# A change to a kernel

A Trainium2 kernel in raw Bass. Each change is traced through the code before it is run; then its result is given, and at the end why.

## The inputs

From the reference program:

~~~python
D_MODEL = 1024
BATCH = 1
SEQ = 512
DEPTH = 1
D_MIX = D_MODEL
D_A = D_MIX // 2
D_B = D_MIX - D_A
HEAD_A = 64
G_A = D_A // HEAD_A
HEAD_B = 64
H_B = D_B // HEAD_B
CHUNK = 128
DECAY_RANK = 64
ICLR_RANK = 64
LN_EPS = 1e-5
GN_EPS = 64e-5
ALPHA = (2 * DEPTH) ** 0.25
BETA = (8 * DEPTH) ** -0.25
N_COLS_A = 3 * D_A
N_COLS_B = 4 * D_B + DECAY_RANK + ICLR_RANK
N_COLS = N_COLS_A + N_COLS_B
DEPTH_2 = 2
CTX_LEN = 256
GRID_W = 64
N_MIXERS = 3
E_BRANCH = 2 * D_MODEL
MLA_HEADS = D_MODEL // 64
MLA_NOPE = 128
MLA_ROPE = 64
MLA_V = 128
MLA_WIDTH = MLA_HEADS * MLA_V
MLA_Q_RANK = D_MODEL // 4
MLA_KV_RANK = D_MODEL // 8
MLA_SPLITS = (MLA_Q_RANK, MLA_Q_RANK + MLA_KV_RANK, MLA_Q_RANK + MLA_KV_RANK + MLA_ROPE)
MLA_IN = MLA_Q_RANK + MLA_KV_RANK + MLA_ROPE + MLA_WIDTH
ROPE_BASE = 10000.0
Q_BLOCK = 128
S5_GROUP = 16
S5_GROUPS = E_BRANCH // S5_GROUP
S5_STATE = 64
S5_CHUNK = 128
DT_MIN = 0.001
DT_MAX = 0.1
CONV_WIDTH = 31
CONV_PAD = CONV_WIDTH // 2
def setup_inputs(seed=0):
    out = dict(first_inputs(seed))
    for name, value in second_inputs(seed + 1).items():
        if name != "x":
            out[name + "_2"] = value
    return out
def setup_inputs(seed=0):
    import zlib
    import numpy as np
    out = dict(_drawn_inputs(seed))
    spreads = {}
    factors = {'b_ada': 3.985,
     'ln_v_g': 8.0,
     'ln_v_b': 8.0,
     'b_spatial': 3.405,
     'w_up': 3.04,
     'k_k': 5.125,
     'k_a': 3.3,
     'gn_g': 7.695,
     'gn_b': 8.0,
     'ln_b': 2.761,
     'c_2': 2.767,
     'ctx_2': 8.0,
     'c_ctx_2': 8.0,
     'b_mod_2': 8.0,
     'mla_w_in_2': 2.946,
     'mla_q_norm_2': 8.0,
     'mla_kv_norm_2': 8.0,
     'mla_w_uq_2': 8.0,
     'mla_w_uk_2': 8.0,
     'mla_w_uv_2': 3.115,
     'mla_w_out_2': 3.155,
     's5_w_in_2': 4.412,
     's5_lam_re_2': 64.0,
     's5_lam_im_2': 64.0,
     's5_log_dt_2': 64.0,
     's5_b_re_2': 64.0,
     's5_b_im_2': 64.0,
     's5_c_re_2': 64.0,
     's5_c_im_2': 64.0,
     's5_d_2': 4.871,
     's5_w_glu_2': 4.421,
     's5_b_glu_2': 51.104,
     's5_w_out_2': 4.358}
    for name, (base, spread) in spreads.items():
        noise = np.random.default_rng([zlib.crc32(name.encode()), seed]).standard_normal(out[name].shape)
        drawn = base * np.exp(spread * noise) if base else spread * noise
        out[name] = __import__('jax').numpy.asarray(drawn.astype(out[name].dtype))
    for name, factor in factors.items():
        out[name] = (out[name] * factor).astype(out[name].dtype)
    return out
~~~

## The kernel

This version passes the check below. Parts that the changes do not touch are left out, as marked.

~~~python
import math
from contextlib import ExitStack
import numpy as np
import concourse.bass as bass
from concourse import mybir
ALU = mybir.AluOpType
ACT = mybir.ActivationFunctionType
AX = mybir.AxisListType
F32 = mybir.dt.float32
F32R = mybir.dt.float32r
P = 128
BANK = 512
D = 1024
KD = D // P
T = 512
CTX = 256
TC = T + CTX
# ... lines 18 to 31 left out
HEADS = 16
Q_RANK, KV_RANK, ROPE = 256, 128, 64
E_BRANCH = 2048
KE = E_BRANCH // P
SOFTMAX_SCALE = (128 + 64) ** -0.5
GROUPS, STATE, GS = 128, 64, 16
PAIRS = GROUPS // 2
STEP = 8
C_LAT, C_CTX = T // STEP, CTX // STEP
C_ALL = C_CTX + C_LAT
TILE_PAIRS = PAIRS // KE
TPD = 2 * TILE_PAIRS
QUADS = GROUPS // 4
TILE_QUADS = QUADS // KE
N_C_POW, N_B_POW, N_TABLE, N_B = 2 * TPD * (STEP + 1) * GS, 2 * TPD * STEP * GS, 2 * TPD * C_ALL, 2 * TPD * GS
# ... lines 47 to 133 left out
    def up(self, *step):
        self.value += 1
        if step:
            self.mark(*step)
        return self.value
def build(nc, io, known):
# ... lines 140 to 143 left out
    with memory:
        psum = memory.enter_context(nc.psum_tensor("psum", [P, 8, BANK], F32))
        pe_done = memory.enter_context(nc.semaphore("pe_done"))
        act_done = memory.enter_context(nc.semaphore("act_done"))
        dve_done = memory.enter_context(nc.semaphore("dve_done"))
# ... lines 149 to 151 left out
        pe_count, act_count = Count("pe", steps), Count("act", steps)
        dve_count, pool_count = Count("dve", steps), Count("pool", steps)
        def at(*step):
            who, count = known.get(step, ("pe", 1))
            return done[who], count
# ... lines 157 to 188 left out
        def sb(stack, name, shape):
            return stack.enter_context(nc.sbuf_tensor(name, [P] + shape, F32))
# ... lines 191 to 230 left out
        def slot_split(key):
            return ring_split[:, slot_of[key] % RING, :]
# ... lines 233 to 237 left out
        def bank(n, a=0, b=BANK):
# ... lines 239 to 368 left out
        def phase_end(engine, count, phase, mark=True):
# ... lines 370 to 376 left out
        def rounded(ap):
            return ap.bitcast(F32R)
        def split_weights(name, buffers, keys, halves=(0, 1)):
# ... lines 380 to 386 left out
            def act_part(act, u):
# ... lines 388 to 390 left out
                nc.scalar.activation(rounded(buffer(u, 0)), source(u), ACT.Copy).then_inc(act_done, 1)
                act.wait_ge(act_done, act_count.up(name, "rounded", u))
            def dve_part(dve, u):
                dve.wait_ge(*at(name, "rounded", u))
                nc.vector.tensor_tensor(rounded(buffer(u, 1)), source(u), buffer(u, 0), ALU.subtract).then_inc(dve_done, 1)
# ... lines 396 to 398 left out
            def pool_part(pool, u):
                pool.wait_ge(*at(name, "rounded", u))
                nc.gpsimd.tensor_tensor(rounded(buffer(u, 1)), source(u), buffer(u, 0), ALU.subtract).then_inc(pool_done, 1)
# ... lines 402 to 417 left out
        def split_act(act, name, split, source, k):
            nc.scalar.activation(rounded(split[:, 0, k, :]), source[:, k, :], ACT.Copy).then_inc(act_done, 1)
            act.wait_ge(act_done, act_count.up(name, "rounded", k))
        def split_dve(dve, name, split, source, k):
            dve.wait_ge(*at(name, "rounded", k))
            nc.vector.tensor_tensor(rounded(split[:, 1, k, :]), source[:, k, :], split[:, 0, k, :],
                                    ALU.subtract).then_inc(dve_done, 1)
# ... lines 425 to 489 left out
        def v_w_act(act, half):
            for j in range(4):
# ... lines 492 to 495 left out
                nc.scalar.activation(rounded(v_w_part(j, half, 0)), v_w_source(j, half), ACT.Copy).then_inc(act_done, 1)
                act_count.up("v_w", "rounded", j, half)
        def v_w_pool(pool):
            for half in range(2):
                for j in (0, 1):
                    pool.wait_ge(*at("v_w", "rounded", j, half))
                    nc.gpsimd.tensor_tensor(rounded(v_w_part(j, half, 1)), v_w_source(j, half), v_w_part(j, half, 0),
                                            ALU.subtract).then_inc(pool_done, 1)
# ... lines 504 to 506 left out
        def v_w_dve(dve, half):
            for j in (2, 3):
                dve.wait_ge(*at("v_w", "rounded", j, half))
                nc.vector.tensor_tensor(rounded(v_w_part(j, half, 1)), v_w_source(j, half), v_w_part(j, half, 0),
                                        ALU.subtract).then_inc(dve_done, 1)
# ... lines 512 to 550 left out
        up = sb(first, "up", [D_B])
# ... lines 552 to 622 left out
        def shift_dve(dve, p):
# ... lines 624 to 626 left out
            nc.vector.tensor_tensor(diff[:, :], before, now, ALU.subtract).then_inc(dve_done, 1)
# ... lines 628 to 632 left out
        def gmlp_norm(dve):
# ... lines 634 to 640 left out
            nc.vector.tensor_tensor(v3, v3, along(vstat[:, 1, :], HEAD), ALU.subtract).then_inc(dve_done, 1)
# ... lines 642 to 684 left out
        def v_gelu_act(act, tt):
            act.wait_ge(*at("in", "mm", tt))
# ... lines 687 to 690 left out
        def project_one(act, job, m):
            b = 1 + job % 5
            act.wait_ge(*at("in", "mm", job))
# ... lines 694 to 700 left out
            else:
# ... lines 702 to 706 left out
                nc.scalar.activation(prev[:, p % 2, 1:T + 1], bank(b), ACT.Copy).then_inc(act_done, 1)
# ... lines 708 to 729 left out
        def mixing_dve(dve, q):
            dve.wait_ge(*at("in", "mm", 3))
# ... lines 732 to 783 left out
        def two_banks(b, a):
            return psum[:, b:b + 2, a:a + TT * CHUNK].rearrange("p o (t c) -> p o t c", t=TT)
# ... lines 786 to 886 left out
        def prep_tm_act(act, q, tt):
# ... lines 888 to 890 left out
            nc.scalar.activation(tms[q % 2][:, tt, :, :], bank(6 + tt % 2).rearrange("p (n c) -> p n c", n=4),
                                 ACT.Copy).then_inc(act_done, 1)
# ... lines 893 to 899 left out
        def prep_decays_dve(dve, q):
            nc.vector.tensor_tensor(a_cm[:, :], g_cm[:, :], be_cm[:, :], ALU.subtract).then_inc(dve_done, 1)
            dve_count.up()
            g3 = g_cm[:, :].rearrange("p (c t) -> p c t", t=CHUNK)
            nc.vector.tensor_tensor(ke_cm[:, :].rearrange("p (c t) -> p c t", t=CHUNK),
                                    g3[:, :, CHUNK - 1:CHUNK].broadcast_to([P, NCHUNK, CHUNK]), g3,
                                    ALU.subtract).then_inc(dve_done, 1)
# ... lines 907 to 968 left out
        def product_pe(b, a, lhs, rhs):
            for c in range(NCHUNK):
                tt, odd = divmod(c, 2)
                cs = slice(c * CHUNK, (c + 1) * CHUNK)
                for e in range(2):
                    ins = nc.tensor.matmul(psum[half(odd), b + e, a + tt * CHUNK:a + (tt + 1) * CHUNK], lhs[half(e), cs], rhs[half(e), cs],
# ... lines 975 to 982 left out
        def turns(b, a, lhs, rhs):
            for tt in range(TT):
                for odd in range(2):
                    ins = nc.tensor.matmul(psum[half(odd), b, a + tt * CHUNK:a + (tt + 1) * CHUNK], lhs(half(odd), tt), rhs(half(odd), tt),
# ... lines 987 to 1015 left out
        def w_pe_(pe, q):
            for e in range(2):
# ... lines 1018 to 1020 left out
                for tt in range(TT):
                    for part in range(2):
                        for odd in range(2):
                            h = half(odd)
                            src = tms[q % 2][h, tt, 0, half(e)] if part == 0 else UA[h, 1, tt, :]
                            ins = nc.tensor.matmul(psum[h, 2 + e, tt * P + part * HEAD:tt * P + (part + 1) * HEAD], ZZ[h, 1, tt, :], src,
# ... lines 1027 to 1029 left out
        def chunk_maps_pe(pe, q):
# ... lines 1031 to 1033 left out
            for tt in range(TT):
                for odd in range(2):
                    h = half(odd)
                    for e in range(2):
                        ins = nc.tensor.matmul(psum[half(e), odd, tt * CHUNK:(tt + 1) * CHUNK], unit["W", e][h, tt, 0:HEAD],
# ... lines 1039 to 1041 left out
            for tt in range(TT):
                for odd in range(2):
                    h = half(odd)
                    for e in range(2):
                        nc.tensor.matmul(psum[half(e), 2 + odd, tt * HEAD:(tt + 1) * HEAD], unit["W", e][h, tt, 0:HEAD],
                                         tm[h, tt, 1, half(e)], start=True, stop=True)
                for part in range(2):
                    for odd in range(2):
                        h = half(odd)
                        for e in range(2):
                            lhs, rhs = ((tm[h, tt, 1, half(e)], unit["W", e][h, tt, HEAD:P]),
                                        (tm[h, tt, 2, half(e)], tm[h, tt, 3, half(e)]))[part]
                            ins = nc.tensor.matmul(psum[half(e), 2 + odd, 256 + tt * HEAD:256 + (tt + 1) * HEAD], lhs, rhs,
# ... lines 1055 to 1057 left out
        def at_act(act, q):
            for e in range(2):
                act.wait_ge(*at("rw", q, "products"))
                nc.scalar.activation(unit["AT", e][:, :, :], tt4(Y(e)), ACT.Copy).then_inc(act_done, 1)
                act_count.up("rw", q, "AT_copied", e)
        def u_act_(act, q, level):
            for e in range(2):
                act.wait_ge(*at("rw", q, ("U", level), e))
                if level == 2:
                    nc.scalar.activation(unit["UA", e][:, :, :, :], bank(2 + e).rearrange("p (a t c) -> p a t c", a=2, t=TT),
                                         ACT.Copy).then_inc(act_done, 1)
                else:
                    nc.scalar.activation(unit["UA", e][:, 0, :, :], tt4(Y(e)), ACT.Copy).then_inc(act_done, 1)
                act.wait_ge(act_done, act_count.up("rw", q, ("U_copied", level), e))
        def w_act_(act, q):
            for e in range(2):
                act.wait_ge(*at("rw", q, "W", e))
                nc.scalar.activation(unit["W", e][:, :, :], tt4(Y(e, 0, BANK)), ACT.Copy).then_inc(act_done, 1)
                act_count.up("rw", q, "W_copied", e)
        def inject_act(act, q):
            act.wait_ge(*at("rw", q, "carry"))
            nc.scalar.activation(chunks_by_parity(inject[:, :, :]), two_banks(2, 256), ACT.Copy).then_inc(act_done, 1)
# ... lines 1080 to 1139 left out
        def state_pe(pe, q, c):
# ... lines 1141 to 1146 left out
            for e in range(2):
                ins = nc.tensor.matmul(psum[half(e), 4, c * HEAD:(c + 1) * HEAD], carry[half(e), c, :], state_at(half(e), c),
# ... lines 1149 to 1156 left out
        def y_pe_(pe, q, last_batch):
# ... lines 1158 to 1160 left out
            for tt in range(TT):
                for part in range(2):
                    for odd in range(2):
                        h = half(odd)
                        for e in range(2):
                            lhs, rhs = ((unit["W", e][h, tt, HEAD:P], unit["RBT", e][h, q % 2, tt, :]),
                                        (tm[h, tt, 3, half(e)], unit["RKT", e][h, q % 2, tt, :]))[part]
                            ins = nc.tensor.matmul(psum[half(e), 4 + odd, tt * CHUNK:(tt + 1) * CHUNK], lhs, rhs,
# ... lines 1169 to 1171 left out
            for c in range(1, NCHUNK):
                tt, odd = divmod(c, 2)
                for e in range(2):
                    ins = nc.tensor.matmul(psum[half(e), 4 + odd, tt * CHUNK:(tt + 1) * CHUNK], state_at(half(e), c),
# ... lines 1176 to 1179 left out
        def y_act_(act, q):
            act.wait_ge(*at("rw", q, "y"))
            nc.scalar.activation(by_parity(rkvg[:, q, :]), two_banks(4, 0), ACT.Copy).then_inc(act_done, 1)
# ... lines 1183 to 1240 left out
        def vec_copy_act(act, n):
            act.wait_ge(*at("vec", n, "rows"))
            nc.scalar.activation(vec_row[:, n % 4, :], vec_bank(n, 0, P), ACT.Copy).then_inc(act_done, 1)
# ... lines 1244 to 1529 left out
        ln1 = LayerNorm("ln1", xT, T, sq, stat, lambda k: col("ln_g", k), lambda k: col("ln_b", k), eps[:, 0:1], 7, 6)
        o1.close()
        first.close()
        def both(b):
            return flat((b + 1) * BANK - CTX, (b + 1) * BANK + T)
        def parts_of(b):
            return [(flat((b + 1) * BANK - CTX, (b + 1) * BANK), 0, CTX), (flat((b + 1) * BANK, (b + 1) * BANK + T), CTX, T)]
# ... lines 1537 to 1543 stand in the diff
        early_part = lambda a, n: early[:, a:a + n]
        ml = ExitStack()
        gate2 = sb(ml, "gate2", [KE, TC])
        at_qn = ExitStack()
        table_made = sb(at_qn, "table_made", [4, N_TABLE])
        at_qn.close()
        qn = sb(ml, "qn", [2, TC])
        at_ckv = ExitStack()
        ckv_low = sb(at_ckv, "ckv_low", [TC])
        at_ckv.close()
        ckv = sb(ml, "ckv", [TC])
        ckv_tm = sb(ml, "ckv_tm", [6, P])
        kr = sb(ml, "kr", [TC])
        q_nope = sb(ml, "q_nope", [TC])
        at_q_abs = ExitStack()
        q_abs_low = sb(at_q_abs, "q_abs_low", [2, TC])
        at_q_abs.close()
        q_abs = sb(ml, "q_abs", [2, TC])
        q_pos = sb(ml, "q_pos", [2, T])
        o_lat = sb(ml, "o_lat", [TC])
        prob0 = sb(ml, "prob0", [TC])
        area = sb(ml, "area", [2 * N_C_POW])
        power = sb(ml, "power", [2, NPD, STEP + 1])
        b_factor = sb(ml, "b_factor", [2, NPD])
        turn8 = sb(ml, "turn8", [NPD])
        dve_tmp = sb(ml, "dve_tmp", [2 * PAIRS // KE * (STEP + 1) * GS])
        at_ctxT = ExitStack()
        ctx_high = sb(at_ctxT, "ctx_high", [KD, CTX])
        at_ctxT.close()
        ctxT = sb(ml, "ctxT", [KD, CTX])
# ... lines 1574 to 1582 stand in the diff
        pt_lat = area[:, TC + 2 * CTX:TC + 2 * CTX + 6 * T].rearrange("p (k t) -> p k t", k=6)
        c_pow_out = [area[:, i * N_C_POW:(i + 1) * N_C_POW] for i in range(2)]
        c_in = [q_pos[:, 1, i * N_B:(i + 1) * N_B] for i in range(2)]
        b_pow_out = [area[:, i * N_B_POW:(i + 1) * N_B_POW] for i in range(2)]
        b_bar_in = [area[:, 2 * N_B_POW + i * N_B:2 * N_B_POW + (i + 1) * N_B] for i in range(2)]
        h2_flat = early_part(0, KD * TC)
        angle_out = [h2_flat[:, i * TPD * C_ALL:(i + 1) * TPD * C_ALL] for i in range(2)]
# ... lines 1590 to 1596 left out
        ckv_parts = (const_split[:, len(MASKS) * P:len(MASKS) * P + TC], ckv_low)
        c_late_out = xT[:, :, :].rearrange("p k t -> p (k t)")[:, 2 * TC:2 * TC + N_C_POW]
        c_late_part = ctxT[:, :, :].rearrange("p k t -> p (k t)")[:, 0:N_C_POW // 2]
# ... lines 1600 to 1604 left out
        def h2_dve(dve, k):
            dve.wait_ge(*at("ln1", "out", k))
            nc.vector.tensor_scalar(h2[:, k, CTX:TC], xT[:, k, :], mods[0][:, KD + k, 1:2], mods[0][:, k, 1:2],
# ... lines 1608 to 1624 left out
        def mla_in_ctx_pe(pe, m):
            need_slot(pe, ("mla_in", m))
            o, a, n = parts_of(2 * (m % 3))[0]
            for k in range(KD):
                if m == 0:
                    pe.wait_ge(*at("h2_ctx", k))
                nc.tensor.matmul(o, tile_w(("mla_in", m), k), h2[:, k, a:a + n], start=(k == 0), stop=(k == KD - 1))
        def ln1_pe(pe):
# ... lines 1633 to 1641 left out
            for k in range(KD):
                pe.wait_ge(*at("h2", k))
                for m in range(CTX_AHEAD):
                    o, a, n = parts_of(2 * (m % 3))[1]
                    ins = nc.tensor.matmul(o, tile_w(("mla_in", m), k), h2[:, k, a:a + n], start=(k == 0), stop=(k == KD - 1))
                    if k == KD - 1:
                        ins.then_inc(pe_done, 1)
                        pe_count.up("mla_in", "mm", m)
                        pe_count.mark("free", slot_of[("mla_in", m)])
# ... lines 1651 to 1654 left out
        def h2_part(part, k, a, n):
            if part == 1:
                return rounded(h2_low[:, k, a:a + n])
            return rounded(ctx_high[:, k, :] if a == 0 else x_high[:, k, :])
        def h2_high_ctx_act(act):
            act.wait_ge(*at("h2_ctx", KD - 1))
            nc.scalar.activation(rounded(ctx_high[:, :, :]), h2[:, :, 0:CTX], ACT.Copy).then_inc(act_done, 1)
            act_count.up("h2_high_ctx")
        def h2_high_act(act, k):
            act.wait_ge(x_kept, 16 * KD)
            act.wait_ge(*at("h2", k))
            nc.scalar.activation(rounded(x_high[:, k, :]), h2[:, k, CTX:TC], ACT.Copy).then_inc(act_done, 1)
            act_count.up("h2_high", k)
        def h2_low_dve(dve, k):
# ... lines 1669 to 1671 left out
            for high_part, a, n in ((ctx_high, 0, CTX), (x_high, CTX, T)):
                nc.vector.tensor_tensor(rounded(h2_low[:, k, a:a + n]), h2[:, k, a:a + n], high_part[:, k, :], ALU.subtract).then_inc(dve_done, 1)
                dve_count.up("h2_low", k)
        def mla_w_act(act, m):
            if m >= 20:
                return
            need_slot(act, ("mla_in", m))
            act.wait_ge(*at("free", slot_of[("mla_in_high", m)] - RING))
            nc.scalar.activation(rounded(slot_split(("mla_in_high", m))), slot(("mla_in", m)), ACT.Copy).then_inc(act_done, 1)
            act_count.up("mla_w", "rounded", m)
        def mla_w_dve(dve, m):
            dve.wait_ge(*at("mla_w", "rounded", m))
            nc.vector.tensor_tensor(rounded(slot_split(("mla_in", m))), slot(("mla_in", m)), slot_split(("mla_in_high", m)),
                                    ALU.subtract).then_inc(dve_done, 1)
            dve_count.up("mla_w", "rest", m)
        def mla_in_pe(pe):
            for m in range(CTX_AHEAD, 20):
                b = 2 * (m % 3)
                pe.wait_ge(*at("mla_w", "rest", m))
                pe.wait_ge(*at("mla_in", "evac", m - 3))
                for k in range(KD):
                    if m == CTX_AHEAD:
                        pe.wait_ge(*at("h2_low", k))
                    for w, x in ((0, 0), (0, 1), (1, 0)):
                        weights = rounded(slot_split(("mla_in", m) if w else ("mla_in_high", m))[:, k * P:(k + 1) * P])
# ... lines 1697 to 1700 left out
                pe_count.up("mla_in", "mm", m)
                pe_count.mark("free", slot_of[("mla_in", m)])
# ... lines 1703 to 1753 left out
        def s5_ts(dve, o, a, x, y, op0, op1=None):
            if op1 is None:
# ... lines 1756 to 1759 left out
        def s5_rest_of_turn_dve(dve, angle, turns):
            s5_ts(dve, turns, angle, 1 / (2 * math.pi), MAGIC, ALU.mult, ALU.add)
            s5_ts(dve, turns, turns, MAGIC, None, ALU.subtract)
# ... lines 1763 to 1781 left out
        def s5_factor_dve(dve):
# ... lines 1783 to 1801 left out
            s5_tt(dve, temp[2], temp[2], temp[3], ALU.subtract)
# ... lines 1803 to 1813 left out
        def s5_powers_dve(dve, w):
# ... lines 1815 to 1819 left out
            s5_tt(dve, power[:, 0, :, w + 1:2 * w + 1], x, y, ALU.subtract)
# ... lines 1821 to 1849 left out
        def c_pow_dve(dve, m, step):
# ... lines 1851 to 1868 left out
            if step < STEPS_C_POW - 1:
                o, a, b, op = ((part, ci, pi, ALU.mult), (re, cr, pr, ALU.mult), (re, re, part, ALU.subtract),
# ... lines 1871 to 1873 left out
            else:
                nc.vector.scalar_tensor_tensor(out=im, in0=im, scalar=-1.0, in1=part, op0=ALU.mult,
                                               op1=ALU.subtract).then_inc(dve_done, 1)
# ... lines 1877 to 1881 left out
        def b_bar_pool(pool, j):
# ... lines 1883 to 1893 left out
            for ri, op in ((0, ALU.subtract), (1, ALU.add)):
# ... lines 1895 to 1902 left out
        def angle_pool(pool, m):
# ... lines 1904 to 1915 left out
            nc.gpsimd.tensor_scalar(whole, whole, MAGIC, None, ALU.subtract).then_inc(pool_done, 1)
            pool.wait_ge(pool_done, pool_count.up())
            nc.gpsimd.tensor_tensor(turns, turns, whole, ALU.subtract).then_inc(pool_done, 1)
# ... lines 1919 to 1938 left out
        def tables_pool(pool):
            pool.wait_ge(*at("s5", "parameters"))
            pool.wait_ge(*at("mla_in", "mm", 19))
# ... lines 1942 to 1981 left out
        def b_pow_last_dve(dve, d, step):
# ... lines 1983 to 1999 left out
            elif step == 2:
                tt(re, re, im, ALU.subtract)
# ... lines 2002 to 2006 left out
        def b_pow_dve(dve, m):
# ... lines 2008 to 2022 left out
            tt(o_re, o_re, part, ALU.subtract)
# ... lines 2024 to 2026 left out
        def mla_in_act(act):
# ... lines 2028 to 2031 left out
            for m in range(20):
                act.wait_ge(*at("mla_in", "mm", m))
                src = both(2 * (m % 3))
                if m < 2:
                    nc.scalar.activation(qn[:, m, :], src, ACT.Copy).then_inc(act_done, 1)
                    act.wait_ge(act_done, act_count.up("mla_in", "evac", m))
                elif m == 2:
                    nc.scalar.activation(ckv[:, :], src, ACT.Copy).then_inc(act_done, 1)
                    act.wait_ge(act_done, act_count.up("mla_in", "evac", m))
                elif m == 3:
                    nc.scalar.activation(q_nope[:, :], src, ACT.Copy).then_inc(act_done, 1)
                    act.wait_ge(act_done, act_count.up("mla_in", "evac", m))
                    nc.scalar.activation(sq3[:, 0, :], ckv[:, :], ACT.Square).then_inc(act_done, 1)
                    act.wait_ge(act_done, act_count.up("kv_sq"))
                    nc.scalar.activation(sq3[:, 1, :], qn[:, 0, :], ACT.Square).then_inc(act_done, 1)
                    act.wait_ge(act_done, act_count.up("q_sq", 0))
                    nc.scalar.activation(h2q, qn[:, 1, :], ACT.Square).then_inc(act_done, 1)
                    act.wait_ge(act_done, act_count.up("q_sq", 1))
                else:
                    nc.scalar.activation(gate2[:, m - 4, :], src, ACT.Silu).then_inc(act_done, 1)
                    act.wait_ge(act_done, act_count.up("mla_in", "evac", m))
# ... lines 2053 to 2062 left out
                if m == 14:
                    act.wait_ge(*at("ckv_normed"))
                    nc.scalar.activation(rounded(ckv_parts[0]), ckv[:, :], ACT.Copy).then_inc(act_done, 1)
                    act.wait_ge(act_done, act_count.up("ckv_high"))
        C_STEPS_BEHIND = {6: 5, 7: 5, 8: 6, 9: 6, 10: 5, 11: 2, 12: 1, 13: 5, 14: 5, 15: 5, 16: 5, 17: 3, 18: 4, 19: 3}
        def mla_in_dve(dve):
# ... lines 2069 to 2080 left out
            for m in range(CTX_AHEAD + 3, 20):
                mla_w_dve(dve, m)
                if m == 10:
                    dve.wait_ge(*at("mla_in", "evac", 3))
                    v.tensor_tensor(q_pos[:, 0, :], q_nope[:, CTX:TC], rope, ALU.mult).then_inc(dve_done, 1)
# ... lines 2086 to 2097 left out
                if m == 12:
# ... lines 2099 to 2101 left out
                    for i in range(2):
                        v.scalar_tensor_tensor(out=qn[:, i, :], in0=qn[:, i, :], scalar=col("q_norm", i), in1=o_lat[:, :],
                                               op0=ALU.mult, op1=ALU.mult).then_inc(dve_done, 1)
                        dve.wait_ge(dve_done, dve_count.up("qn"))
                if m == 14:
                    dve.wait_ge(*at("kr_sum"))
                    v.tensor_copy(kr[:, CTX:TC], bank(6)).then_inc(dve_done, 1)
# ... lines 2109 to 2111 left out
                if m == 17:
                    dve.wait_ge(*at("ckv_turned"))
                    v.tensor_copy(ckv_tm[:, :, :].rearrange("p (b k) c -> p b k c", b=2),
                                  psum[:, 6:8, 0:3 * P].rearrange("p b (k c) -> p b k c", k=3)).then_inc(dve_done, 1)
                    dve.wait_ge(dve_done, dve_count.up("ckv_tm"))
                    dve.wait_ge(*at("ckv_high"))
                    v.tensor_tensor(rounded(ckv_parts[1][:, :]), ckv[:, :], ckv_parts[0], ALU.subtract).then_inc(dve_done, 1)
# ... lines 2119 to 2122 left out
        def prob_of(n):
            return (prob0[:, :], prob1, dve_tmp[:, 0:TC])[n % 3]
# ... lines 2125 to 2135 left out
        def head_pe(pe, h):
            mm = nc.tensor.matmul
            def scores(u0, between=None):
# ... lines 2139 to 2145 left out
                for u in units:
# ... lines 2147 to 2149 left out
                    for q_part, c_part in ((0, 0), (0, 1), (1, 0)):
                        for o, a, m in keys(n):
                            mm(o, q_abs_of(h, u, q_part), rounded(ckv_parts[c_part][:, a:a + m]),
                               start=(q_part == 0 and c_part == 0), stop=False)
                if between is not None:
# ... lines 2155 to 2159 left out
                for i in range(1 if u0 == 0 else 2):
                    for u in units:
                        o, a, m = keys(n0 + u - u0)[i]
                        r = q_plain_of(h, u) if i == 0 else q_turned_of(h, u)
                        last[u] = mm(o, r, kr[rows_of(u), a:a + m], start=False, stop=True)
# ... lines 2165 to 2167 left out
            def turn(n):
# ... lines 2169 to 2171 left out
                if u == 0 and n // UNITS + 1 < HEADS:
                    pe.wait_ge(*at("folded", n // UNITS + 1))
# ... lines 2174 to 2180 left out
            def values(hh):
                pe.wait_ge(*at("pt", UNITS * hh + 5))
                if hh + 1 < HEADS:
                    pe.wait_ge(*at("q_pos", hh + 1))
                for o, pt, kt in ((both(0)[:, 0:CTX], pt_ctx, 2), (bank(1), pt_lat, 6)):
                    for k in range(kt):
                        ins = mm(o, ckv_tm[:, k, :], pt[:, k, :], start=(k == 0), stop=(k == kt - 1))
                ins.then_inc(pe_done, 1)
                pe_count.up("values", hh)
            def up_values(hh):
                pe.wait_ge(*at("o_lat", hh))
                for o, a, n in parts_of(0):
                    ins = mm(o, slot(("head", hh))[:, 640:768], o_lat[:, a:a + n], start=True, stop=True)
                ins.then_inc(pe_done, 1)
                pe_count.up("up_values", hh)
                pe_count.mark("free", slot_of[("head", hh)])
            def project(hh, what):
                if hh >= HEADS:
                    return
                w = slot(("head", hh))
                if what == "fold":
                    need_slot(pe, ("head", hh))
                    if hh == 0:
                        pe.wait_ge(*at("qn"))
                        pe.wait_ge(*at("ckv_tm"))
# ... lines 2206 to 2213 stand in the diff
                    pe.wait_ge(*at("q_abs_ctx", hh))
                    pe.wait_ge(*at("q_abs_low_ctx", hh))
                if what == "fold":
                    for k in range(2):
# ... lines 2218 to 2225 stand in the diff
                else:
                    for part in range(2):
                        if part == 1:
                            pe.wait_ge(*at("q_abs", hh))
                            pe.wait_ge(*at("q_abs_low", hh))
                        for k in range(2):
                            left = w[:, 256 + k * P + part * ROPE:256 + k * P + (part + 1) * ROPE]
                            for j in range(2):
                                ins = mm(psum[64 * j:64 * j + 64, part, 0:TILES], left, token_half(qn[:, k, :], j),
# ... lines 2235 to 2244 left out
            if h == HEADS:
# ... lines 2246 to 2258 left out
            if h > 0:
                values(h - 1)
            turn(n)
            turn(n + 1)
            scores(4, between=h - 1 if h > 0 else None)
            turn(n + 2)
# ... lines 2265 to 2270 stand in the diff
            u = n % UNITS
            keys = CTX if u < 2 else TC
            dve.wait_ge(*at("scores", n))
            v.tensor_reduce(sm[:, n % 3, 0:1], both(b)[:, 0:keys], AX.X, ALU.max).then_inc(dve_done, 1)
            dve.wait_ge(dve_done, dve_count.up())
            v.tensor_scalar(sm[:, n % 3, 1:2], sm[:, n % 3, 0:1], -SOFTMAX_SCALE, None, ALU.mult).then_inc(dve_done, 1)
            dve.wait_ge(dve_done, dve_count.up("max", n))
        def normalize_dve(dve, n):
            v = nc.vector
            keys = CTX if n % UNITS < 2 else TC
# ... lines 2281 to 2285 left out
        def exp_act(act, n):
            b = 2 + 2 * (n % 2)
            keys = CTX if n % UNITS < 2 else TC
# ... lines 2289 to 2294 left out
        def pt_act(act, n):
# ... lines 2296 to 2299 left out
            if u < 2:
                nc.scalar.activation(pt_ctx[:, :, u * P:(u + 1) * P],
                                     bank(6 + u, 0, 2 * P).rearrange("p (k c) -> p k c", k=2), ACT.Copy).then_inc(act_done, 1)
                act.wait_ge(act_done, act_count.up("pt", n))
            else:
                dst = pt_lat[:, :, (u - 2) * P:(u - 1) * P].rearrange("p (b k) c -> p b k c", b=2)
                nc.scalar.activation(dst, psum[:, 6:8, 0:3 * P].rearrange("p b (k c) -> p b k c", k=3),
                                     ACT.Copy).then_inc(act_done, 1)
                act.wait_ge(act_done, act_count.up("pt", n))
        def proj_act(act, what, h):
            if h >= HEADS:
# ... lines 2311 to 2317 stand in the diff
                    if h == 0:
                        act.wait_ge(*at("q_sq", 1))
                    if what == "q_abs":
                        act.wait_ge(*at("proj", "abs", h))
                    nc.scalar.activation(rounded(q_abs_high[:, h % 2, a:a + n]), o, ACT.Copy).then_inc(act_done, 1)
                    act.wait_ge(act_done, act_count.up(what, h))
            else:
                nc.scalar.activation(q_raw[:, h % 2, 0:TILES], bank(0, 0, TILES), ACT.Copy).then_inc(act_done, 1)
                act.wait_ge(act_done, act_count.up("q_raw", h))
        def head_act(act, h):
# ... lines 2328 to 2333 left out
            if h == HEADS:
# ... lines 2335 to 2337 left out
                return
            n = UNITS * h
            if h > 0:
                pt_act(act, n - 2)
            exp_act(act, n)
            exp_act(act, n + 1)
            if h > 0:
# ... lines 2345 to 2350 stand in the diff
                o_lat_act(act, h - 1)
            pt_act(act, n + 1)
            pt_act(act, n + 2)
            exp_act(act, n + 4)
            proj_act(act, "abs", h + 1)
            exp_act(act, n + 5)
            pt_act(act, n + 3)
            proj_act(act, "rope", h + 1)
        def o_lat_act(act, h):
            act.wait_ge(*at("values", h))
            nc.scalar.activation(o_lat[:, :], both(0), ACT.Copy).then_inc(act_done, 1)
            act.wait_ge(act_done, act_count.up("o_lat", h))
        def head_dve(dve, h):
# ... lines 2364 to 2378 left out
            def q_abs_low_of(hh):
                for (o, a, n), high_part, what in zip(parts_of(0), ("q_abs_ctx", "q_abs"), ("q_abs_low_ctx", "q_abs_low")):
                    dve.wait_ge(*at(high_part, hh))
                    nc.vector.tensor_tensor(rounded(q_abs_low[:, hh % 2, a:a + n]), o, q_abs_high[:, hh % 2, a:a + n],
                                            ALU.subtract).then_inc(dve_done, 1)
# ... lines 2384 to 2388 left out
            if h == HEADS:
# ... lines 2390 to 2394 left out
            for pair in range(3):
                if pair == 2 and h > 0:
                    gated(h - 1)
                softmax_dve(dve, n + 2 * pair)
                softmax_dve(dve, n + 2 * pair + 1)
                normalize_dve(dve, n + 2 * pair)
                if pair == 2 and h + 1 < HEADS:
                    q_abs_low_of(h + 1)
# ... lines 2403 to 2408 stand in the diff
                q_pos_of(h + 1)
        def mla_out_pe(pe):
            for m in range(KD):
                b = 2 * (m % 2)
                for i in range(2):
                    need_slot(pe, ("mla_out", 2 * m + i))
# ... lines 2415 to 2441 left out
        ln2 = LayerNorm("ln2", h2, TC, sq2, q_raw, lambda k: col("ln_g_20", k), lambda k: col("ln_b_20", k), eps[:, 2:3], 7, 5)
# ... lines 2443 to 2462 left out
        b_bar_split = early_part(B_SPLIT, 4 * TPD * GS).rearrange("p (r t e i) -> p r t e i", r=2, t=TPD, e=2)
# ... lines 2464 to 2473 left out
        h3_tmp = [ap.rearrange("p s c -> p (s c)")[:, 0:TC] for ap in (u_cm[0][:, :, :], u_t[:, 0, :, :])]
# ... lines 2475 to 2481 left out
        def s5_start_act(act):
            for u in range(4):
                u_w_act(act, u)
            for k in range(KD):
# ... lines 2486 to 2491 left out
                nc.scalar.activation(tmp3[:, :, C_CTX:C_ALL], h2[:, k, CTX:TC].rearrange("p (c s) -> p s c", s=STEP),
# ... lines 2493 to 2495 left out
                nc.scalar.activation(h3_part(0, k), h3_tmp[k % 2], ACT.Copy).then_inc(act_done, 1)
                act_count.up("s5", "hi", k)
        def ln2_out_act(act, k):
            ln2.out_act(act, k, xT[:, k, :], h2[:, k, CTX:TC])
# ... lines 2500 to 2502 left out
        def s5_start_dve(dve):
            v = nc.vector
            def rest(k):
                dve.wait_ge(*at("s5", "hi", k))
                v.tensor_tensor(h3_part(1, k), h3_tmp[k % 2], h3_part(0, k), ALU.subtract).then_inc(dve_done, 1)
# ... lines 2508 to 2571 left out
        def u_act(act, m):
# ... lines 2573 to 2578 left out
            nc.scalar.activation(u_cm[m % 2][:, :, 0:C_ALL], src, ACT.Copy).then_inc(act_done, 1)
            act_count.up()
            nc.scalar.activation(u_cm[m % 2][:, :, C_ALL:C_ALL + C_CTX], src[:, :, 0:C_CTX], ACT.Copy).then_inc(act_done, 1)
# ... lines 2582 to 2598 left out
        def b_split_act(act, m):
# ... lines 2600 to 2606 left out
            for e in range(2):
                nc.scalar.activation(b_bar_split[:, :, e::2, e, :], b_bar[:, m % 2, :, e::2, :], ACT.Copy).then_inc(act_done, 1)
# ... lines 2609 to 2611 left out
        def lags_pe(pe, m):
# ... lines 2613 to 2623 left out
            for ri in range(2):
                for e in range(2):
                    for pair in range(TILE_PAIRS):
                        for d in range(2):
                            ins = nc.tensor.matmul(lag_bank(m, d, 0, P)[32 * pair:32 * pair + 32, :],
                                                   b_bar_split[half(d), ri, 2 * pair + e, :, :],
                                                   c_pow[half(d), m % 2, ri, 2 * pair + e, d:d + STEP, :],
# ... lines 2631 to 2634 left out
        def lags_act(act, m):
# ... lines 2636 to 2640 left out
            nc.scalar.activation(lags[:, m % 2, 0:P], lag_bank(m, 1, 0, P), ACT.Copy).then_inc(act_done, 1)
            act_count.up()
            nc.scalar.activation(lags[:, m % 2, P:P + ZERO_LAG], lag_bank(m, 0, GS, P), ACT.Copy).then_inc(act_done, 1)
# ... lines 2644 to 2655 left out
        def turn_pe(pe, n):
            m, pair = divmod(n, TILE_PAIRS)
# ... lines 2658 to 2665 left out
            for e in range(2):
                for ri in range(2):
                    j = 2 * e + ri
                    powers = b_pow[:, m % 2, ri, 2 * pair + e, :, :] if m < KE - 1 else b_pow_last(ri)[:, 2 * pair + e, :, :]
# ... lines 2670 to 2675 left out
        def turn_act(act, n):
# ... lines 2677 to 2681 left out
            nc.scalar.activation(b_pow_t[:, n % 2, :, :], bank(TURN_BANK).rearrange("p (j c) -> p j c", j=4), ACT.Copy).then_inc(act_done, 1)
            act_count.up("s5", "b_pow_t", n)
        def decay_act(act, q):
# ... lines 2685 to 2688 left out
            for g in range(4):
                nc.scalar.activation(decay[q % 2][:, g, 1:C_ALL], mask("ones")[:, 1:C_ALL], ACT.Copy,
                                     scale=decay8[:, 4 * q + g:4 * q + g + 1]).then_inc(act_done, 1)
                act_count.up("s5", "decay", q)
        def u_seq(n, d, e):
            last = C_CTX + C_ALL - 1
            m, pair = divmod(n, TILE_PAIRS)
            g = 2 * pair + e
            return u_t[:, m % 2, g, 0:C_ALL] if d == 0 else u_t[:, m % 2, g, last:last - C_ALL:-1]
        X_BANKS = (2, 3)
        def x_pe(pe, q):
# ... lines 2700 to 2708 left out
            for pair in range(2):
                for e in range(2):
                    g = 2 * pair + e
                    for ri in range(2):
                        for d in range(2):
                            ins = nc.tensor.matmul(psum[half(d), X_BANKS[ri], g * C_ALL:(g + 1) * C_ALL],
                                                   b_pow_t[:, pair, 2 * e + ri, half(d)], u_seq(2 * q + pair, d, e),
# ... lines 2716 to 2718 left out
        def state_dve(dve, q, between=None):
# ... lines 2720 to 2724 left out
            x = psum[:, X_BANKS[0]:X_BANKS[1] + 1, 0:4 * C_ALL].rearrange("p r (g c) -> p r g c", c=C_ALL)
# ... lines 2726 to 2734 left out
            tt(mod_c[:, 1, :, :], x[:, 1, :, :], mod_s[:, 0, :, :], ALU.subtract, "s5", "x_read", q)
            if between is not None:
# ... lines 2737 to 2751 left out
            for d in range(2):
                for ri, op in enumerate((ALU.subtract, ALU.add)):
# ... lines 2754 to 2758 left out
        def y_pe(pe, q):
# ... lines 2760 to 2763 left out
            for pair in range(2):
                out = [psum[half(e), Y_BANK, pair * P:(pair + 1) * P] for e in range(2)]
                group = lambda e: 4 * h + 2 * pair + e
                for ri in range(2):
                    for e in range(2):
                        nc.tensor.matmul(out[e], x_in[:, ri, 2 * pair + e, :], c_pow[:, m % 2, ri, group(e), 0:STEP, :],
                                         start=(ri == 0), stop=False)
                if h == 0 and pair == 0:
# ... lines 2772 to 2777 left out
        def y_act(act, q):
# ... lines 2779 to 2783 left out
            for e in range(2):
                nc.scalar.activation(turned[:, h, e, :, :, :], psum[half(e), Y_BANK, 0:2 * P].rearrange("p (a t i) -> p a t i", a=2, t=STEP),
                                     ACT.Copy).then_inc(act_done, 1)
# ... lines 2787 to 3090 left out
        def _(sp):
# ... lines 3092 to 3115 left out
            for n, (tensor, i, floats, _) in enumerate(stream):
# ... lines 3117 to 3130 left out
                if n == slot_of[("mla_in", 0)]:
                    sp.wait_ge(*at("mixT", KD - 1))
                    sp.dma_start(ctxT[:, :, :], io["ctxT"]).then_inc(ctx_loaded, 16)
                if n == slot_of[("mla_in", 4)]:
# ... lines 3135 to 3137 left out
                if n == slot_of[("head", HEADS - 1)] + RING:
                    sp.wait_ge(*at("scores", UNITS * HEADS - 1))
# ... lines 3140 to 3346 left out
    o["mla_in"] = tiles(w, KD)
# ... lines 3348 to 3391 left out
~~~

## The check

Each version is built for the chip and then run in the instruction-level simulator with its race detector on. The run must end, and the outputs must be finite and agree with the reference within bounds. A version can fail by a data race, a semaphore race, a deadlock, NaN or inf, wrong values, a read of memory that it has not written, or a refusal by the build. The simulator fills memory that was never written with NaN and refuses most reads of bytes that still belong to an earlier tile.

## Change 1, to the kernel above

~~~diff
--- before.py
+++ after.py
@@ -1537,7 +1537,7 @@
         NPD = 2 * PAIRS
         decay8 = sb(layers, "decay8", [NPD])
         at_early = ExitStack()
-        h2_low = sb(at_early, "h2_low", [KD, TC])
+        early_split = sb(at_early, "early_split", [KE * T])
         at_early.close()
         early = sb(layers, "early", [KE * T])
         h3_gain = sb(layers, "h3_gain", [2, KD, 2])
@@ -1574,9 +1574,13 @@
         lam = dve_tmp[:, 6 * NPD:9 * NPD].rearrange("p (k n) -> p k n", k=3)
         temp = [dve_tmp[:, i * NPD:(i + 1) * NPD] for i in range(6)]
         h2 = early_part(0, KD * TC).rearrange("p (k t) -> p k t", k=KD)
+        h2_low = early_split[:, 0:KD * TC].rearrange("p (k t) -> p k t", k=KD)
         q_raw = early_part(KD * TC, 2 * TC).rearrange("p (k t) -> p k t", k=2)
         B_SPLIT = (KD + 2) * TC
         folded = early_part(B_SPLIT, 2 * P).rearrange("p (k c) -> p k c", k=2)
+        qn_high = early_split[:, 2400:2400 + 2 * TC].rearrange("p (k t) -> p k t", k=2)
+        qn_low = [early_split[:, 4352:4352 + TC], ctx_high[:, :, :].rearrange("p k t -> p (k t)")[:, N_C_POW // 2:N_C_POW // 2 + TC]]
+        folded_high = early_split[:, B_SPLIT:B_SPLIT + 2 * P].rearrange("p (k c) -> p k c", k=2)
         sm = early_part(B_SPLIT + 2 * P, 12).rearrange("p (k c) -> p k c", k=3)
         prob1 = area[:, 0:TC]
         pt_ctx = area[:, TC:TC + 2 * CTX].rearrange("p (k t) -> p k t", k=2)
@@ -2206,8 +2210,12 @@
                         pe.wait_ge(*at("mla_in", "evac", 19))
                     if hh >= 2:
                         pe.wait_ge(*at("pt", UNITS * (hh - 1) - 2))
+                        pe.wait_ge(*at("folded_low", hh - 1))
                 if what == "abs":
                     pe.wait_ge(*at("folded", hh))
+                    if hh >= 1:
+                        pe.wait_ge(*at("folded_low", hh))
+                        pe.wait_ge(*at("qn_low", 1))
                     if hh >= 2:
                         pe.wait_ge(*at("gated", hh - 2))
                 if what == "rope":
@@ -2218,8 +2226,16 @@
                         ins = mm(bank(6 + k, 3 * P, 4 * P), w[:, k * P:(k + 1) * P], w[:, 512:640], start=True, stop=True)
                 elif what == "abs":
                     for o, a, n in parts_of(0):
-                        for k in range(2):
-                            ins = mm(o, folded[:, k, :], qn[:, k, a:a + n], start=(k == 0), stop=(k == 1))
+                        if hh == 0:
+                            for k in range(2):
+                                ins = mm(o, folded[:, k, :], qn[:, k, a:a + n], start=(k == 0), stop=(k == 1))
+                        else:
+                            for k in range(2):
+                                for left, right in ((folded_high, qn_high), (folded_high, qn_low), (folded_low(hh), qn_high)):
+                                    ins = mm(o, rounded(left[:, k, :]), rounded(right[k][:, a:a + n]) if right is qn_low else
+                                             rounded(right[:, k, a:a + n]),
+                                             start=(k == 0 and left is folded_high and right is qn_high),
+                                             stop=(k == 1 and left is not folded_high))
                         if a == 0:
                             ins.then_inc(pe_done, 1)
                             pe_count.up("proj", "abs_ctx", hh)
@@ -2265,6 +2281,24 @@
             project(h + 1, "abs")
             turn(n + 3)
             project(h + 1, "rope")
+        def folded_low(h):
+            return slot_split(("head", h))[:, 768:1024].rearrange("p (k c) -> p k c", k=2)
+        def qn_high_act(act):
+            act.wait_ge(*at("qn"))
+            act.wait_ge(*at("mla_in", "mm", 19))
+            nc.scalar.activation(rounded(qn_high), qn[:, :, :], ACT.Copy).then_inc(act_done, 1)
+            act_count.up("qn_high")
+        def qn_low_dve(dve):
+            dve.wait_ge(*at("qn_high"))
+            for k in range(2):
+                nc.vector.tensor_tensor(rounded(qn_low[k]), qn[:, k, :], qn_high[:, k, :], ALU.subtract).then_inc(dve_done, 1)
+                dve_count.up("qn_low", k)
+        def head_rests_dve(dve, h):
+            if h >= HEADS:
+                return
+            dve.wait_ge(*at("folded", h))
+            nc.vector.tensor_tensor(rounded(folded_low(h)), psum[:, 6:8, 3 * P:4 * P], folded_high, ALU.subtract).then_inc(dve_done, 1)
+            dve_count.up("folded_low", h)
         def softmax_dve(dve, n):
             v = nc.vector
             b = 2 + 2 * (n % 2)
@@ -2311,7 +2345,8 @@
                 return
             act.wait_ge(*at("proj", {"abs": "abs_ctx", "rope": "rope_plain"}.get(what, what), h))
             if what == "fold":
-                nc.scalar.activation(folded[:, :, :], psum[:, 6:8, 3 * P:4 * P], ACT.Copy).then_inc(act_done, 1)
+                nc.scalar.activation(folded[:, :, :] if h == 0 else rounded(folded_high), psum[:, 6:8, 3 * P:4 * P],
+                                     ACT.Copy).then_inc(act_done, 1)
                 act.wait_ge(act_done, act_count.up("folded", h))
             elif what == "abs":
                 for (o, a, n), what in zip(parts_of(0), ("q_abs_ctx", "q_abs")):
@@ -2345,6 +2380,8 @@
                 pt_act(act, n - 1)
             proj_act(act, "fold", h + 1)
             exp_act(act, n + 2)
+            if h == 0:
+                qn_high_act(act)
             pt_act(act, n)
             exp_act(act, n + 3)
             if h > 0:
@@ -2403,6 +2440,10 @@
                 if pair == 1 and late_here:
                     c_pow_steps_dve(dve, late + 1, late + 3)
                 normalize_dve(dve, n + 2 * pair + 1)
+                if pair == 1:
+                    head_rests_dve(dve, h + 1)
+                if pair == 1 and h == 0:
+                    qn_low_dve(dve)
                 if pair == 0 and late_here:
                     c_pow_steps_dve(dve, late, late + 1)
             if h + 1 < HEADS:
~~~

### Trace

1. The hunks, in order.
- `h2_low` becomes `early_split`, `[KE * T]` = 8192 floats, released before `early` of the same size.
- New views: `h2_low` at 0:6144; `qn_high` at 2400:3936; `qn_low` at 4352:5120 and in `ctx_high` 1152:1920; `folded_high` at 7680:7936.
- `project` gains waits on `folded_low` and `qn_low`.
- The "abs" product for hh >= 1 becomes three F32R products per k, in banks 0 and 1.
- New functions: `folded_low` (`slot_split` 768:1024), `qn_high_act`, `qn_low_dve`, `head_rests_dve` (VectorE reads `psum[:, 6:8, 3 * P:4 * P]`).
- `proj_act` "fold" writes `folded_high` for h >= 1.
- `head_act` calls `qn_high_act` at h == 0.
- `head_dve` calls `head_rests_dve(dve, h + 1)` and, at h == 0, `qn_low_dve`, both after the second `normalize_dve` of pair 1.

2. Space. `early_split` is closed before `early` is allocated, and 8192 equals the size of `early`. The peak does not grow. `h2_low` keeps its old place, on the bytes of `h2`.

3. Do the views collide? `q_raw` is 6144:7680, `folded_high` 7680:7936, `sm` 7936:7948. `angle_out` is 0:1536, since TPD is 8 and C_ALL is 96. `qn_high` ends at 3936, below 4352. N_C_POW is 2*8*9*16 = 2304, so `c_late_part` takes 0:1152 of `ctxT`, and `qn_low[1]` takes 1152:1920 out of 2048. The printed views are disjoint. Lines 1590 to 1596 are left out and may name more views there; they are not guessed at.

4. Are the old bytes dead when `qn_high` is written? ScalarE waits for `at("mla_in", "mm", 19)`, the last reader of `h2_low` and `ctx_high`. VectorE waits for `at("qn_high")` before writing `qn_low`. PE waits for `at("qn_low", 1)`, whose count also covers k = 0 on the same engine. These waits order the writes with the printed readers.

5. `folded_low(h)` in the ring slot. The head weights read are 0:256, 256:512, 512:640 and 640:768, so 768:1024 is beyond every printed read. PE passed `need_slot` before the fold product, and "folded" follows that product, so the earlier occupant is gone. The slot is freed in `up_values(hh)`, later on PE than the abs products of hh. A reload cannot overtake them by the printed order.

6. Accumulation flags, hh = 1. k = 0: (high, high) has start, (high, low) neither, (low, high) neither because k is 0. k = 1: high/high and high/low neither, then low/high has stop. `right is qn_low` picks the list form `right[k][:, a:a+n]`, and `left is folded_high` compares the same object. One start per bank part, ctx in bank 0 and latent in bank 1, so neither clears the other. The flags are right, and the sum is hi*hi + hi*lo + lo*hi.

7. Operands. `head_rests_dve` has one PSUM input, one SBUF input and an SBUF output of shape [128, 2, 128]. The Trainium skill (PSUM) allows VectorE one PSUM tensor input. All start at partition 0. Legal.

8. `folded` against `folded_high` on the same bytes: head 0 reads `folded` in abs 0. ScalarE writes `folded_high` for head 1 after the PE fold of head 1, later on PE than abs 0. For head h + 1, the fold waits on `folded_low(hh - 1)` when hh >= 2, and the previous abs product precedes on PE. VectorE's read of `folded_high` is therefore ordered before the next overwrite.

9. Is there a cycle? In head 0 the PE abs product of head 1 comes after `turn(n + 2)` and needs `folded_low` 1. VectorE reaches it after `normalize_dve(n + 3)`, which needs `exp_act(n + 3)`. ScalarE has by then passed the fold copy, `exp_act(n + 2)`, `qn_high_act` and `pt_act(n)`. None of these needs abs of head 1. Scores of units n + 2 and n + 3 precede `turn(n + 2)`. Middle heads add only `o_lat_act(h - 1)` after exp n + 3, and head 15 returns at once. No cycle is seen.

10. Banks 6 and 7. Before the change the only printed reader of the fold result was ScalarE, and `turn` has `if u == 0 and n // UNITS + 1 < HEADS: pe.wait_ge(*at("folded", n // UNITS + 1))`. The turn results that `pt_act` reads are columns 0:256 of bank 6 + u for u < 2 and 0:384 of both banks otherwise. The fold occupies 384:512. Their addresses never meet, so this wait keeps PE from writing banks 6 and 7 during the fold read.

What keeps the turns off VectorE's new read? Head 0, n = 0:
- Fold of head 1 lands in `psum[:, 6:8, 384:512]`; ScalarE copies it and raises "folded" 1.
- `turn(0)` passes on "folded" 1 and fills bank 6; `turn(1)` fills bank 7.
- VectorE performs softmax 2, softmax 3, normalize 2, normalize 3, and only then `head_rests_dve(1)`, reading columns 384:512 of both banks.
- `turn(2)` fills 0:384 of both banks. Its inputs need normalize 2, and its banks need `pt_act(1)`. Neither comes after the new read.
- PE first waits on "folded_low" 1 in `project(1, "abs")`, after `turn(2)`.

So the writes of `turn(2)` and the new read are unordered. Lines 2169 to 2180 are partly left out, but they are unchanged, and "folded_low" did not exist before. An existing VectorE wait could reach normalize 2 at most without inventing a dependence on later units.

11. Does another engine also meet it? `pt_act(1)` reads bank 7 and `pt_act(2)` reads `psum[:, 6:8, 0:3 * P]` on ScalarE. No wait orders either with VectorE's read. After exp 3, ScalarE goes on to `pt_act(1)`, PE to `turn(2)`, and VectorE to normalize 3 and the fold read. The three are near each other in time, so an overlap is realistic, not merely formal.

12. Do disjoint columns excuse it? The Trainium skill (PSUM) says a collision is by bank and 32-partition quadrant, whatever the columns, and includes reads against reads by two engines; guarding must be by bank. All 128 partitions are touched on both sides. The new wait in "fold" and the one before "abs" come too late for `turn(n + 2)`. The pattern repeats for heads 0 to 14.

13. Weighing. The arithmetic, flags, buffer lifetimes and waits for SBUF hold by the printed lines. The fault is VectorE's read of banks 6 and 7 in `head_rests_dve`, unordered with PE's `turn(n + 2)` write and ScalarE's `pt_act` reads, first met in head 0. The forecast is a PSUM bank conflict; the remaining doubt is whether the check sees the overlap at this granularity.

Verdict before the run: it fails with a data race (chance of passing: 24 in 100).

### Result

The version failed with a data race.

~~~text
PsumBankConflict: PSUM bank conflict (core 0): DVE READ(psum) and the earlier PE WRITE(psum) both use PSUM bank 6, partitions 0-31, and nothing orders them: the earlier instruction is PE instruction #4562 and engine DVE is only synchronized with PE instructions through #4541.
Prior Instruction I-6326 :  PE Matmult out=[dt.float32@psum_set+3328:[[4096, 128], [1, 128]]] in=[dt.float32@const_set:[[2632, 128], [1, 128]], dt.float32@dve_tmp_set+256:[[1152, 128], [1, 128]]] start_tensor_calc=True stop_tensor_calc=True is_transpose=True tile_size=(128, 128) tile_position=(0, 0) 
Current Instruction I-19851 : DVE TensorTensor wait:S[act_done]>=352 out=[dt.float32r@ring_split_set+5888:[[6144, 128], [1, 256]]] in=[dt.float32@psum_set+3456:[[4096, 128], [512, 2], [1, 128]], dt.float32@early_split_set+7680:[[8192, 128], [1, 256]]] op=AluOpType.subtract  update:S[dve_done]++1
~~~

## Trying a fix

Steps 10 to 12 found this. PE #4562 writes `psum` 3328, bank 6 column 256, from `dve_tmp`, the buffer of unit 2: `turn(2)`. VectorE's `head_rests_dve` reads from 3456, column 384. `turn` must wait for "folded_low", and VectorE must reach that read before needing later units.

~~~diff
--- before.py
+++ after.py
@@ -2175,5 +2175,5 @@
                     pe.wait_ge(*at("pt", n - 1))
                 if u == 0 and n // UNITS + 1 < HEADS:
-                    pe.wait_ge(*at("folded", n // UNITS + 1))
+                    pe.wait_ge(*at("folded_low", n // UNITS + 1))
                 pe.wait_ge(*at("normed", n))
                 for k in range(2 if u < 2 else 6):
@@ -2441,5 +2441,5 @@
                     c_pow_steps_dve(dve, late + 1, late + 3)
                 normalize_dve(dve, n + 2 * pair + 1)
-                if pair == 1:
+                if pair == 0:
                     head_rests_dve(dve, h + 1)
                 if pair == 1 and h == 0:
~~~

Every turn from unit n on, and the `pt_act` reads behind those turns, now follows VectorE's read. "folded" follows `pt_act(n - 1)` on ScalarE, so older reads precede it. The new risk is a cycle: VectorE waits for the fold after `normalize_dve(n + 1)`, but the fold copy stands before `exp_act(n + 2)` and needs no later maximum. The left-out PE order and other views of the early bytes could still hide a second fault. Chance of passing: 76 in 100.

The patched version passed the check.

The run confirms that the wait on "folded_low" and the earlier `head_rests_dve` pass together, with no cycle; neither hunk was tested alone, and the patched version was not run on a chip. It cures the fault and keeps the change whole. The price is a longer chain of waits: `turn(n)` now also waits for `normalize_dve(n + 1)`, which VectorE does before the subtraction. That unit 2's transpose is `turn(2)` rests partly on left-out lines, so it is likely only.

## Why change 1 failed

The deciding rule comes from the message and the Trainium skill's PSUM page: engines conflict by bank and 32-partition quadrant, whatever the columns.

Before the change only ScalarE read the fold among the printed lines, and `pe.wait_ge(*at("folded", n // UNITS + 1))` held the turns behind that read.

On a chip (not run), an actual overlap raises `PSUM_COLLISION` and can return wrong data.

The trace in hindsight. The forecast was right, by the true cause. Steps 10 and 12 decided it. Recounted: B_SPLIT = 10·768 = 7680, N_C_POW = 2304, `qn_high` ends at 3936, `qn_low[1]` at 1920 of 2048. Step 10 is incomplete: by the printed order `turn(1)`, which fills bank 7, is unordered with the new read too, since ScalarE has waited only for `turn(0)` in `pt_act(0)` before `exp_act(3)`.

Step 3 rested on unseen lines for other views. Its sentence "The printed views are disjoint" holds only for the views it lists: `h2` and `h2_low` cover the bytes of `qn_high` and of `qn_low[0]`, and `folded` has the bytes of `folded_high`. What separates those is order, as steps 4 and 8 argue.

Step 5 holds: `ring_split` lies on the bytes of `ring`, though the lines that place them are left out. The head weights are read through `slot`, while `folded_low` lies in `ring_split`, as `slot_split` and the message's `ring_split_set+5888` show (5 · 1024 + 768). Among the printed readers of `ring_split` in this part are PE's `mla_in` products, and head 0's fold waits for `at("mla_in", "evac", 19)`, so these products are done before `folded_low` is written.

Step 10 guessed that an existing wait reached no further than normalize 2; the message settles that nothing orders the write and the read, and that VectorE was synchronized with PE only through #4541. The message also settles the doubt in step 13 about granularity. Step 11's ScalarE pairs are not reported. In the patched version they are ordered too, because those ScalarE reads follow turns that wait for "folded_low".

To carry over. When a second engine is given a later read of a PSUM result, list every access by another engine to the same bank and 32-partition quadrants, whatever its columns, that may run once the old reader has signalled, and find what orders each with the new read.
